# Hybrid attention and SSD mixer block with gated feed-forward layer

A Trainium2 kernel in Tile, and a series of changes to it. Each change is traced through the code, then its result is given.

The kernel projects 1072 token rows, runs pooling, convolution, SSD and attention branches through DRAM tiles, and then works through nine token tiles of output projection, residual and norm, each turned into `T` and `HT`. The feed-forward layer takes units 0 and 1 by ordinary products and units 2 to 21 by seven block products each; every product is three matmul passes over `F32R` high and low parts. Weight splits sit in a rotating list `places`, which `prep` pops and `used` refills two products later, while `h_steps` forms the activation differences in `HT`, `T` and `H2`. Activations and their differences go to `actd`, return through `act_more`, and the down products add into `res`, whose columns are turned, normalised and stored at the end. Data dependencies between engines, DMA completion and slot reuse are tracked by the framework in program order.

## The inputs

The reference program's inputs, by name, type and shape:

~~~text
x_prompt: float32 [1, 1024, 1024]
x_sample: float32 [1, 32, 1024]
cache_fox_k: float32 [1, 1, 256, 6, 64]
cache_fox_v: float32 [1, 1, 256, 6, 64]
cache_fox_logf: float32 [1, 1, 256, 6]
state_pool: float32 [1, 1, 15, 256]
state_conv: float32 [1, 1, 3, 640]
state_ssd: float32 [1, 1, 6, 64, 64]
meta_tokens: float32 [16, 1024]
ln_pre_mix: float32 [1, 1024]
ln_post_mix: float32 [1, 1024]
ln_pre_ffn: float32 [1, 1024]
ln_post_ffn: float32 [1, 1024]
w_in: float32 [1, 1024, 2444]
fox_f_bias: float32 [1, 6]
pool_w: float32 [1, 4, 64, 64]
pool_scale: float32 [1, 256]
conv_w: float32 [1, 4, 640]
conv_b: float32 [1, 640]
dt_bias: float32 [1, 6]
a_log: float32 [1, 6]
d_skip: float32 [1, 6]
ssd_norm: float32 [1, 384]
w_out: float32 [1, 1024, 1024]
w_gate: float32 [1, 1024, 2816]
w_up: float32 [1, 1024, 2816]
w_down: float32 [1, 2816, 1024]
~~~

## The kernel

This version passes the check below. Parts that the changes do not touch are left out, as marked.

~~~python
import math
from contextlib import ExitStack
import concourse.bass as bass
import concourse.tile as tile
from concourse import mybir
from concourse._compat import with_exitstack
F32 = mybir.dt.float32
F32R = mybir.dt.float32r
AF = mybir.ActivationFunctionType
ALU = mybir.AluOpType
PSUM = bass.MemoryType.PSUM
DRAM = bass.MemoryType.DRAM
P = 128
D = 1024
NK = 8
NT = 1072
NS = 32
NM = 16
PAST = 256
KEYS = PAST + NT
EPS = 1e-6
NFF = 22
BIG = 2.0 ** 100
TOFF = [0] + [48 + 128 * i for i in range(8)]
TROW = [48] + [128] * 8
CH = [(0, 304), (304, 384), (688, 384)]
MAXC = 384
F0 = 6
SFILL = 1000.0
TICK = (2700.0, 2450.0, 1700.0, 1450.0)
PASSES = ((0, 0), (0, 1), (1, 0))
CTILES = [(0, 1, 2), (3, 4, 5), (6, 7, 8)]
CHN = 528
PART = (slice(0, 272), slice(272, 528))
PIECES = [[(0, 16 * c, 16, 0)] + [(4 * c + 1 + i, 0, 128, 16 + 128 * i) for i in range(4)] for c in range(2)]
# ... lines 36 to 38 left out
def tile_hybrid_trunk(ctx: ExitStack, tc: tile.TileContext, a: dict):
    nc = tc.nc
    sync = nc.sync
    def hi_of(out, in_, scale=None):
        if scale is None:
            nc.scalar.activation(out, in_, AF.Copy)
        else:
            nc.scalar.activation(out, in_, AF.Copy, scale=scale)
    def lo_of(out, in_, hi):
        nc.vector.tensor_tensor(out=out, in0=in_, in1=hi.bitcast(F32), op=ALU.subtract)
    def lo_of_sbuf(out, in_, hi):
        nc.gpsimd.tensor_tensor(out=out, in0=in_, in1=hi.bitcast(F32), op=ALU.subtract)
    def mm(out, lhsT, rhs, start, stop):
        return nc.tensor.matmul(out, lhsT, rhs, start=start, stop=stop, skip_group_check=True)
    def rsqrt_of(out, ssq, n, tmp, ssq2=None):
        v, r2 = tmp
        gp = nc.gpsimd
        if ssq2 is None:
            gp.tensor_scalar(v, ssq, n * EPS, None, op0=ALU.add)
        else:
            gp.tensor_scalar(v, ssq, ssq2, n * EPS, op0=ALU.add, op1=ALU.add)
        gp.tensor_tensor(out=out, in0=v, in1=mhalf[: v.shape[0], : v.shape[1]], op=ALU.pow)
        if v.shape[1] == 1:
            gp.tensor_scalar(r2, out, out, v, op0=ALU.mult, op1=ALU.mult)
        else:
            gp.tensor_tensor(out=r2, in0=out, in1=out, op=ALU.mult)
            gp.tensor_tensor(out=r2, in0=r2, in1=v, op=ALU.mult)
        gp.tensor_scalar(r2, r2, -0.5 * n ** 0.5, 1.5 * n ** 0.5, op0=ALU.mult, op1=ALU.add)
        gp.tensor_tensor(out=out, in0=out, in1=r2, op=ALU.mult)
    PSB = {"mm": 2, "sm": 6, "s": 2, "t": 3, "o": 1}
    psM = tc.alloc_tile_pool(name="psM", bufs=1, space=PSUM)
    psp = [tc.alloc_tile_pool(name="psA", bufs=1, space=PSUM)]
    where = {"mm": psM}
    def new_psum(name):
        psp[0].release()
        psp[0] = tc.alloc_tile_pool(name=name, bufs=1, space=PSUM, reuse_waits="tile")
    def psum(tag, name):
        return where.get(tag, psp[0]).tile([P, 512], F32, tag=tag, bufs=PSB[tag], name=name)
    dr = ctx.enter_context(tc.tile_pool(name="dr", bufs=1, space=DRAM))
    G = ctx.enter_context(tc.tile_pool(name="G", bufs=1, side="left"))
    T = G.tile([P, 2, NK, NT], F32R, name="T")
    ident = G.tile([P, P], F32, name="ident")
    mhalf = G.tile([P, 16], F32, name="mhalf")
    nc.vector.memset(mhalf, -0.5)
    def rawtile(name):
        return G.tile([P, D], F32, tag="raw", bufs=4, name=name)
    qd = [dr.tile([2, P, NT], F32, name=f"qd{p}") for p in range(3)]
    kd = [dr.tile([2, P, KEYS], F32, name=f"kd{p}") for p in range(3)]
    vd = [dr.tile([KEYS, 2, 64, 2], F32, name=f"vd{p}") for p in range(3)]
    pd = dr.tile([2, 2, P, NT], F32, name="pd")
    sd = dr.tile([NT, 384], F32, name="sd")
    od = dr.tile([3, 2, P, NT], F32, name="od")
    rd = dr.tile([6, NT], F32, name="rd")
    cd = dr.tile([6, KEYS], F32, name="cd")
    ad = dr.tile([6, NT], F32, name="ad")
    totd = dr.tile([6, 10], F32, name="totd")
    x1d = dr.tile([NT, D], F32, name="x1d")
    ppd = dr.tile([NT, D], F32, name="ppd")
    small = G.tile([P, 24], F32, name="small")
# ... lines 98 to 100 left out
    t1s = G.tile([P, 2, 9], F32, name="t1s")
    nc.scalar.activation(t1s[:, 0, 0:1], mhalf[:, 0:1], AF.Tanh)
    WH = tc.alloc_tile_pool(name="WH", bufs=1, side="left")
    identr = WH.tile([P, P], F32R, name="identr")
    am = WH.tile([P, P], F32R, name="am")
    am0 = WH.tile([48, 304], F32R, name="am0")
    A0 = tc.alloc_tile_pool(name="A0", bufs=1, side="left")
    rbc = A0.tile([P, NT], F32, name="rbc")
    WK = tc.alloc_tile_pool(name="WK", bufs=1, side="left")
    A1 = tc.alloc_tile_pool(name="A1", bufs=1, side="right")
    gpre = A1.tile([P, NK], F32, name="gpre")
    rstd1 = A1.tile([P, 9], F32, name="rstd1")
    hr = A1.tile([P, 9], F32, name="hr")
    ssq1 = A1.tile([P, 9], F32, name="ssq1")
    t1 = A1.tile([P, 2, 9], F32, name="t1")
    fdt = A1.tile([P, 9, 12], F32, name="fdt")
    sp = A1.tile([P, 9, 12], F32, name="sp")
    ncs = A1.tile([P, 9, 6], F32, name="ncs")
    ecs = A1.tile([P, 9, 6], F32, name="ecs")
    dte = A1.tile([P, 9, 6], F32, name="dte")
    tots = A1.tile([P, 6, 10], F32, name="tots")
    etot = A1.tile([P, 10, 3], F32, name="etot")
    ZP = tc.alloc_tile_pool(name="ZP", bufs=1, side="right")
    zt = ZP.tile([P, 9, 384], F32, name="zt")
    WT = tc.alloc_tile_pool(name="WT", bufs=1, side="right")
    XS = tc.alloc_tile_pool(name="XS", bufs=1, side="right")
    pin = tc.keep_in_program_order
    def load_x(c, k2):
        c0, n = CH[c]
        raw = XS.tile([P, 2, MAXC], F32, tag="xraw", bufs=4, name=f"xr{c}_{k2}")
# ... lines 131 to 138 left out
    def row_scales(g):
        for t in CTILES[g]:
            R, o = TROW[t], TOFF[t]
            xt = XS.tile([P, D], F32, tag="xtok", bufs=3, name=f"xt{t}")
# ... lines 143 to 158 left out
    for k2 in range(4):
        load_x(0, k2)
        for k in (2 * k2, 2 * k2 + 1):
            raw = WT.tile([P, 396], F32, tag="wtraw", bufs=4, name=f"wzr{k}")
            sync.dma_start(raw, a["wz"][:, k])
            hl = WT.tile([P, 2, 396], F32R, tag="wthl", bufs=8, name=f"wzh{k}")
# ... lines 165 to 183 left out
    FREE_AT = {3: 0, 6: 1, 8: 2}
# ... lines 185 to 187 left out
    for t in range(9):
# ... lines 189 to 194 left out
        th = WT.tile([P, 384], F32, tag="th", bufs=2, name=f"th{t}")
# ... lines 196 to 201 left out
    def kweights(idx):
        raw = rawtile(f"wkr{idx}").rearrange("p (k c) -> p k c", k=NK)
        sync.dma_start(raw, a["wx"][idx])
        hl = WH.tile([P, 2, NK, P], F32R, tag="wkhl", bufs=2, name=f"wkh{idx}")
# ... lines 206 to 220 left out
    def allof(gen):
        for i, _ in enumerate(gen):
            if i == 22:
                while beside:
                    beside.pop(0)()
    def evac_ext(dst, pre):
        def f(ps, ci, c0, n):
            if c0 == 0:
# ... lines 229 to 234 left out
    XB = tc.alloc_tile_pool(name="XB", bufs=1, side="right")
    xbc = XB.tile([P, 5, NT], F32, name="xbc")
    state_p = XB.tile([P, 192], F32, name="state_p")
    state_s = XB.tile([P, 192], F32, name="state_s")
    sync.dma_start(state_s, a["stateT"])
    sync.dma_start(nrm, a["ssd_normT"])
    FD = tc.alloc_tile_pool(name="FD", bufs=1, side="right")
    sgn = FD.tile([P, 12], F32, name="sgn")
    nc.vector.memset(sgn[:, 0:6], -1.0)
    nc.vector.memset(sgn[:, 6:12], 1.0)
    bia = FD.tile([P, 12], F32, name="bia")
    sync.dma_start(bia[:, 0:6], a["fox_f_bias"].partition_broadcast(P))
    sync.dma_start(bia[:, 6:12], a["dt_bias"].partition_broadcast(P))
    def b9(ap):
        return ap.unsqueeze(1).to_broadcast([P, 9, ap.shape[-1]])
    w = FD.tile([P, 9, 12], F32, name="w")
    nc.vector.tensor_tensor(out=w, in0=fdt, in1=b9(bia), op=ALU.add)
    nc.vector.tensor_tensor(out=w, in0=w, in1=b9(sgn), op=ALU.mult)
    e1 = FD.tile([P, 9, 12], F32, name="e1")
    nc.vector.scalar_tensor_tensor(out=e1, in0=w, scalar=-1.0, in1=w, op0=ALU.mult, op1=ALU.min)
    nc.scalar.activation(e1, e1, AF.Exp)
    s1 = FD.tile([P, 9, 12], F32, name="s1")
# ... lines 257 to 259 left out
    s2 = FD.tile([P, 9, 12], F32, name="s2")
    nc.vector.tensor_mul(s2, s1, s1)
    pl = FD.tile([P, 9, 12], F32, name="pl")
# ... lines 263 to 268 left out
    na = FD.tile([P, 6], F32, name="na")
    sync.dma_start(na, a["a_log"].partition_broadcast(P))
    nc.scalar.activation(na, na, AF.Exp)
    f2 = FD.tile([P, 9, 38], F32, name="f2")
# ... lines 273 to 276 left out
    CV = tc.alloc_tile_pool(name="CV", bufs=1, side="right")
    EW = 30 + NT
    def cv_tile(tag, name):
        return CV.tile([P, EW], F32, tag=tag, bufs={"ext": 2, "cv": 4}[tag], name=name)
    pc = CV.tile([P, 2, 17], F32, name="pc")
    sync.dma_start(pc, a["c_pool"])
    psc = CV.tile([P, 2], F32, name="psc")
    sync.dma_start(psc, a["pool_scaleT"])
    pw = CV.tile([P, 2, P], F32, name="pw")
# ... lines 286 to 289 left out
    def pool_products(i, diff):
        for (d0, c0, n) in ((15, 0, 32), (62, 32, 272), (334, 304, 384), (718, 688, 384)):
            ps = psum("sm", f"pp{i}_{c0}")
            pin(mm(ps[:, :n], pw[:, i], diff[:, d0:d0 + n], True, True))
            po = WK.tile([P, 2, MAXC], F32R, tag="qkhl", bufs=3, name=f"po{i}_{c0}")
# ... lines 295 to 324 left out
    SI = FD.tile([38, KEYS], F32, name="SI")
    nc.gpsimd.memset(SI[:, :PAST], 0.0)
    cl = FD.tile([6, PAST], F32, name="cl")
# ... lines 328 to 336 left out
    lf = FD.tile([38, KEYS], F32, tag="neg", name="lf")[:6, :NT]
    nc.scalar.activation(lf, SI[0:6, PAST:], AF.Copy, scale=-1.0)
    sync.dma_start(a["o_logf"], lf)
    sm_ = FD.tile([38, KEYS], F32, tag="neg", name="scanm")
    sync.dma_start(sm_, a["c_scan"])
    SC = FD.tile([38, KEYS], F32, name="SC")
    nc.vector.tensor_tensor_scan(out=SC, data0=sm_, data1=SI, initial=0.0, op0=ALU.mult, op1=ALU.add)
    SCT = FD.tile([38, 10], F32, name="SCT")
# ... lines 345 to 349 left out
    ncl = FD.tile([38, KEYS], F32, tag="neg", name="ncl")[:6]
# ... lines 351 to 374 left out
    cw = CV.tile([P, 5, 5], F32, name="cw")
    sync.dma_start(cw, a["conv_wb"])
    nc.vector.tensor_scalar(cw, cw, 0.5, None, op0=ALU.mult)
    for i in range(5):
# ... lines 379 to 386 left out
        W = 3 + NT
# ... lines 388 to 402 left out
    def arrival(nbytes):
        queue[0] = max(queue[0], clock[0]) + nbytes / 330.0
        return queue[0] + LATE[0]
    def pause(ns):
        at = clock[0] + ns
        while clock[0] < at:
            yield
    vt_tag = ["sm"]
    RAWCOST = [1.0]
    hold = []
    LATE = [3000.0]
# ... lines 414 to 430 left out
    def whole(g):
        for _ in g:
            clock[0] += 1000.0
# ... lines 434 to 438 left out
    def qk_tile(name):
        return WK.tile([P, MAXC], F32, tag="qk", bufs=3, name=name)
    def hl_tile(name):
        return WK.tile([P, 2, MAXC], F32R, tag="qkhl", bufs=3, name=name)
    def split_out(src, dst, c0, n, nm):
        hl = hl_tile(f"hl{nm}")
        hi_of(hl[:, 0, :n], src)
# ... lines 446 to 448 left out
        sync.dma_start(dst[:, :, c0:c0 + n].rearrange("j p n -> p j n"), hl[:, :, :n].bitcast(F32))
    def v_rows(p, src, hl, tiles, row0):
        parts = [(R, [t for t in tiles if t[1] == R]) for R in (48, P)]
        views = []
# ... lines 453 to 520 left out
    WA = None
    wkh, Wo, given = {}, {}, {}
    def wh_tile(k, first=False):
        Wo[k] = WH.tile([P, 2, NK, P], F32R, tag="wkhl", bufs=2, name=f"wo{k}").rearrange("p j k c -> p j (k c)")
        rawq.insert(0 if first else len(rawq), out_weights(Wo[k], k))
    def early_loads(k):
        wh_tile(k, True)
        if k == 5:
            rawq.extend(late_ssd(u) for u in UN[:2])
    def weights_steps(idx):
# ... lines 531 to 535 left out
        hl = WH.tile([P, 2, NK, P], F32R, tag="wkhl", bufs=2, name=f"wkh{idx}")
# ... lines 537 to 541 left out
    QKV = [(j, p) for p in range(3) for j in range(3)]
    def widx(i):
        j, p = QKV[i]
        return 7 + p + 3 * j
# ... lines 546 to 584 left out
    SS = tc.alloc_tile_pool(name="SS", bufs=1, side="right")
    dsk = SS.tile([P, 384], F32, name="dsk")
    sync.dma_start(dsk, a["dskip_bc"].partition_broadcast(P))
    msr = SS.tile([P, P + 48], F32, name="msr")
    sync.dma_start(msr, a["c_smask"])
    def bc64(ap, R):
        return ap.unsqueeze(2).to_broadcast([R, ap.shape[1], 64])
    Ls = {}
    def ssd_load(t):
        R, o = TROW[t], TOFF[t]
        Ls[t] = SS.tile([P, 6, P], F32, tag="L", bufs=3, name=f"L{t}")
        sync.dma_start(Ls[t][:R, :, :R], ad[:, o:o + R].partition_broadcast(R))
    def ssd_mask(t):
        R = TROW[t]
# ... lines 599 to 601 left out
    def ssd_chunk(t):
        R, o = TROW[t], TOFF[t]
        L = Ls[t]
# ... lines 605 to 607 left out
        xb = SS.tile([P, 512], F32, tag="xb", bufs=2, name=f"xb{t}")
# ... lines 609 to 617 left out
        xd = SS.tile([P, 6, 64], F32, tag="xd", bufs=2, name=f"xd{t}")
        nc.gpsimd.tensor_tensor(out=xd[:R], in0=xs3, in1=bc64(sp[:R, t, 6:12], R), op=ALU.mult)
        xde = SS.tile([P, 6, 64], F32, tag="xde", bufs=2, name=f"xde{t}")
        nc.gpsimd.tensor_tensor(out=xde[:R], in0=xd[:R], in1=bc64(dte[:R, t], R), op=ALU.mult)
        M = SS.tile([P, 6, P], F32, tag="M", bufs=2, name=f"M{t}")
        def decay(g):
            for h in range(3 * g, 3 * g + 3):
                nc.scalar.activation(L[:R, h, :R], L[:R, h, :R], AF.Exp, bias=ncs[:R, t, h:h + 1])
# ... lines 626 to 633 left out
        y = SS.tile([P, 384], F32, tag="y", bufs=3, name=f"y{t}")
# ... lines 635 to 639 left out
        RO = 32 if t == 0 else P
# ... lines 641 to 646 left out
        yt = SS.tile([P, 6, 64], F32, tag="yt", bufs=2, name=f"yt{t}")
# ... lines 648 to 679 left out
    E_ = mybir.EngineType
# ... lines 681 to 708 left out
    HA = tc.alloc_tile_pool(name="HA", bufs=1, side="right")
    HB = tc.alloc_tile_pool(name="HB", bufs=1, side="right")
    AT = tc.alloc_tile_pool(name="AT", bufs=1, side="right")
    HW = 2 * KEYS + 2 * NT + 12 * P
    heads, ready = {}, {}
    def prep(h):
        pr, hb = h // 2, 64 * (h % 2)
        H = (HB if h % 2 else HA).tile([P, HW], F32R, tag="H", name=f"H{h}")
        K, Q, QL = H[:, :KEYS], H[:, KEYS:KEYS + NT], H[:64, KEYS + NT:KEYS + 2 * NT]
        bc = H[:, KEYS + 2 * NT:2 * KEYS + 2 * NT]
        V = H[:, 2 * KEYS + 2 * NT:HW - P].rearrange("p (t c) -> p t c", c=P)
        Vm = H[:, HW - P:]
        heads[h] = (Q, QL, K, V, Vm, bc)
        v = vd[pr][:, h % 2].rearrange("r d j -> r (d j)")
        hs = slice(hb, hb + 64)
        loads = [(K[:64], kd[pr][0, hs]), (Q[:64], qd[pr][0, hs]), (K[64:], kd[pr][1, hs]), (Q[64:], qd[pr][0, hs]),
                 (QL, qd[pr][1, hs]), (bc, cd[h].partition_broadcast(P)),
# ... lines 726 to 728 left out
        for i, (dst, src) in enumerate(loads):
            if len(dst.shape) == 2 and dst.shape[1] > 1024:
                m = dst.shape[1] // 2
                for s in (slice(0, m), slice(m, 2 * m)):
                    sync.dma_start(dst[:, s].bitcast(F32), src[:, s])
            else:
                sync.dma_start(dst.bitcast(F32), src)
            at = arrival(4 * P * (KEYS if i == 5 else NT if i == 9 else KEYS // 2))
            if i % 2:
                yield
        ready[h] = at
    UN = [(0,), (1, 2), (3, 4), (5, 6), (7, 8)]
    OCH = [(0, 304), (304, 256), (560, 256), (816, 256)]
    def late_pool(j):
        for s in (slice(0, NT // 2), slice(NT // 2, NT)):
            sync.dma_start(T[:, :, 3 + j, s].bitcast(F32), pd[j].rearrange("j p n -> p j n")[:, :, s])
        given["pool", j] = arrival(8 * P * NT)
    def late_ssd(ts_):
        R, o, n = TROW[ts_[0]], TOFF[ts_[0]], len(ts_)
        y = rawtile(f"sr{o}")[:, :384 * n].rearrange("p (t c) -> p t c", t=n)
        sync.dma_start(y[:R], sd[o:o + R * n].rearrange("(t p) c -> p t c", p=R))
        yield from pause(arrival(4 * P * 384 * n) - clock[0])
        for i, t in enumerate(ts_):
            nc.gpsimd.tensor_scalar(y[:R, i], y[:R, i], rstds[:R, t:t + 1], None, op0=ALU.mult)
        yield from pause(2000.0)
        while WA is None:
            yield
        for i, t in enumerate(ts_):
            o = TOFF[t]
            while hold:
                yield
            hold.append(t)
            ps = psum(vt_tag[0], f"sT{t}")
            for j in range(3):
                nc.tensor.transpose(ps[:, j * P:j * P + R], y[:R, i, j * P:(j + 1) * P], ident[:R, :R])
            yield
            v = ps[:, :384].rearrange("p (i r) -> p i r", i=3)[:, :, :R]
            hi_of(T[:, 0, 5:8, o:o + R], v)
            yield 0.5
            lo_of(T[:, 1, 5:8, o:o + R], v, T[:, 0, 5:8, o:o + R])
            hold.clear()
            given["ssd", t] = clock[0]
    def late_attn(pr, c0, n):
        cs = slice(c0, c0 + n)
        w = rawtile(f"or{pr}_{c0}")[:, :3 * n].rearrange("p (j n) -> p j n", j=3)
        x = w[:, 0]
        sync.dma_start(w[:, 0:2], od[pr].rearrange("h (d j) n -> (h d) j n", j=2)[:, :, cs])
        for h in range(2):
            sync.dma_start(w[64 * h:64 * h + 64, 2], rd[2 * pr + h, cs].partition_broadcast(64))
        yield from pause(arrival(4 * P * 3 * n) - clock[0])
        nc.gpsimd.tensor_tensor(out=x, in0=x, in1=w[:, 1], op=ALU.add)
        nc.gpsimd.tensor_tensor(out=x, in0=x, in1=w[:, 2], op=ALU.mult)
        yield from pause(5.0 * n + 1500.0)
        hi_of(T[:, 0, pr, cs], x)
        yield 0.5
        lo_of_sbuf(T[:, 1, pr, cs], x, T[:, 0, pr, cs])
        given["attn", pr, c0] = clock[0]
# ... lines 786 to 801 left out
    EARLY = (5, 6, 7)
    def partial_products():
# ... lines 804 to 810 left out
        for t in range(9):
# ... lines 812 to 815 left out
            st = WA.tile([P, D], F32, tag="pp", bufs=2, name=f"pp{t}")
# ... lines 817 to 829 left out
    PAD = P - NM
    SW = [PAD + 1040] * 4 + [PAD + NM + 4 * P] * 2
    Sring = [AT.tile([P, n], F32, name=f"S{i}") for i, n in enumerate(SW)]
    for Sf in Sring:
        nc.gpsimd.memset(Sf[:, :PAD], 0.0)
    def geom(t):
        return TROW[t], TOFF[t], (0 if t == 0 else PAST + NS), (304 if t == 0 else NM + P * t)
# ... lines 837 to 846 left out
    def place(t):
        free = [i for i in ring if SW[i] >= PAD + geom(t)[3]]
        return free[-1] if free else None
    def s_products(h, u, t, j, nch):
        Q, QL, K, V, Vm, bc = heads[h]
        R, o, k0, Lk = geom(t)
        if j == 0:
            st = AT.tile([P, 4], F32, tag="st", bufs=6, name=f"st{h}_{t}")
# ... lines 855 to 858 left out
            if t in (0, 1, 3, 5, 7):
                rows[h, u] = AT.tile([P, 2], F32, tag="rs", bufs=4, name=f"rs{h}_{u}")
# ... lines 861 to 899 left out
    def t_turn(h, u, g, ng):
        ps = psum("t", f"t{h}_{u}_{g}")
        PT = AT.tile([P, 2, 2, 256], F32R, tag="PT", bufs=3, name=f"PT{h}_{u}_{g}")
        if u == 0:
            PT = PT.rearrange("p a b c -> p (a b c)")[:, :288].rearrange("p (j b q) -> p j b q", j=2, b=3)
            S = tiles[h, 0][0][:, PAD:]
# ... lines 906 to 927 left out
    def o_products(h, u, g, ng):
# ... lines 929 to 932 left out
        PT = PTs.pop((h, u, g))
# ... lines 934 to 946 left out
    def o_out(h, u):
        po = po_of.pop((h, u))
        c0, nq = TOFF[UN[u][0]], (256 if u else 48)
        tmp = AT.tile([P, 256], F32, tag="otmp", bufs=3, name=f"ot{h}_{u}")
# ... lines 951 to 959 left out
    HX = None
    while ti < len(Tgroups) or tolo or toprod or toout or torec or later:
# ... lines 962 to 1035 left out
        if WA is None and not filler and headsdone >= 2 and not side:
            WK.release()
            A0.release()
            WA = tc.alloc_tile_pool(name="WA", bufs=1, side="left")
            Wo[7] = WA.tile([P, 2, D], F32R, name="wo7")
# ... lines 1041 to 1047 left out
        if headsdone >= 5 and HX is None:
            HX = HA.tile([P, HW], F32R, tag="H", name="HX")
# ... lines 1050 to 1065 left out
    psp[0] = tc.alloc_tile_pool(name="psC", bufs=1, space=PSUM, reuse_waits="tile")
# ... lines 1067 to 1069 left out
    FG = tc.alloc_tile_pool(name="FG", bufs=1, side="right")
    HT = FG.tile([P, 4, NK // 2 * CHN], F32, tag="ht", name="HT")
    C = tc.alloc_tile_pool(name="C", bufs=1, side="right")
    gpm = C.tile([P, D], F32, name="gpm")
    gpf = C.tile([P, D], F32, name="gpf")
    ct = {}
    def c_loads(t):
        R, o = TROW[t], TOFF[t]
        part = WA.tile([P, D], F32, tag="pp", bufs=2, name=f"cp{t}")
        sync.dma_start(part[:R], ppd[o:o + R])
        x1 = C.tile([P, D], F32, tag="cx1", bufs=3, name=f"cx1{t}")
        st = C.tile([P, 8], F32, tag="cst", bufs=3, name=f"cst{t}")
        ct[t] = [R, o, part, None, x1, st, []]
    def c_load_x(t):
        R, o = TROW[t], TOFF[t]
        ct[t][3] = xt = C.tile([P, D], F32, tag="cx", bufs=3, name=f"cx{t}")
        sync.dma_start(xt[:R], a["x"][o:o + R])
    def c_wait(t, ks):
        while not c_ready(t, ks):
            clock[0] += 400.0
            steps()
# ... lines 1091 to 1095 left out
    def c_products(t, n, ks):
        R, o, part, xt, x1, st, pss = ct[t]
        if ks[0] == 0:
            pss.append(psum("mm", f"wo{t}_{n}"))
        ps = pss[n]
        for k in ks:
            for j, (i0, i1) in enumerate(PASSES):
                mm(ps[:R], T[:, i0, k, o:o + R], Wo[k][:, i1, 512 * n:512 * n + 512],
                   k == 0 and j == 0, k == 4 and j == 2)
    def c_add(t, n):
        R, o, part, xt, x1, st, pss = ct[t]
        s = slice(512 * n, 512 * n + 512)
        nc.vector.tensor_tensor(out=x1[:R, s], in0=pss[n][:R], in1=part[:R, s], op=ALU.add)
        nc.scalar.activation(pss[n][:R], x1[:R, s], AF.Square, accum_out=st[:R, n:n + 1])
    def c_rstd(t, i):
        R, o, part, xt, x1, st, pss = ct[t]
        rsqrt_of(st[:R, i:i + 1], st[:R, 5 * i:5 * i + 1], D, (st[:R, 3:4], st[:R, 4:5]),
                 None if i else st[:R, 1:2])
# ... lines 1114 to 1118 left out
    def c_residual(t):
        R, o, part, xt, x1, st, pss = ct[t]
        nc.vector.tensor_tensor(out=x1[:R], in0=x1[:R], in1=xt[:R], op=ALU.add)
    def c_square(t):
        R, o, part, xt, x1, st, pss = ct[t]
        sync.dma_start(x1d[o:o + R], x1[:R])
        nc.scalar.activation(xt[:R], x1[:R], AF.Square, accum_out=st[:R, 5:6])
    actd = dr.tile([7, P, NFF // 2, CHN], F32, name="actd")
    wsd = dr.tile([NFF // 2, P, 2, D], F32, name="wsd")
    def c_turn(t, evac):
        xt, R = ct[t][3], (TROW[t] if t else NS)
        for b in range(2):
# ... lines 1131 to 1134 left out
            evac.append((t, b, ps))
    def h_block(q):
        return HT[:, q].rearrange("p (k n) -> p k n", k=4)
    def c_turned(t, b, ps):
        v = ps.rearrange("p (i r) -> p i r", i=4)
        for c in range(2):
            for (tt, r0, n, off) in PIECES[c]:
                if tt != t:
                    continue
                o, x = h_block(2 * b + c)[:, :, off:off + n], v[:, :, r0:r0 + n]
                if c == 0:
                    hi, lo = [T[:, j, 4 * b:4 * b + 4, off:off + n] for j in range(2)]
                    hi_of(hi, x)
                    lo_of(lo, x, hi)
                elif t == 8:
                    hi, lo = [t_slot(4 + 2 * b + j)[:, :, off:off + n] for j in range(2)]
                    hi_of(hi, x)
                    lo_of(lo, x, hi)
                nc.scalar.activation(o, x, AF.Copy)
    def c_parts(off, n):
        for b in range(2):
            x = h_block(2 * b + 1)[:, :, off:off + n]
            split(*[t_slot(4 + 2 * b + j)[:, :, off:off + n] for j in range(2)], x)
        c_diffs(off, n)
    def c_diffs(off, n):
        b11, b12, b22 = [h_block(q)[:, :, off:off + n] for q in (0, 1, 3)]
        dv.tensor_tensor(out=b11, in0=b12, in1=b11, op=SUB)
        dv.tensor_tensor(out=b12, in0=b22, in1=b12, op=SUB)
    SUB, ADD = ALU.subtract, ALU.add
    dv = nc.vector
    def split(hi, lo, raw, eng=None):
        hi_of(hi, raw)
        (eng or dv).tensor_tensor(out=lo, in0=raw, in1=hi.bitcast(F32), op=SUB)
    SLOT = NK // 2 * CHN
    H2 = [None]
    def t_slot(m):
        return T[:, m % 2, 4 * (m // 2 % 2):4 * (m // 2 % 2) + 4, CHN * (m // 4):CHN * (m // 4) + CHN]
    def h_slot(i, j):
        m = 2 * SLOTS7.index(i) + j
        return t_slot(m) if m < 8 else H2[0][:, m - 8].rearrange("p (k n) -> p k n", k=4)
    def h_steps():
        t1, t3, b21, b22 = [h_block(q) for q in range(4)]
        c_diffs(400, 128)
        yield
        for k in range(0, 4, 2):
            split(h_slot(7, 0)[:, k:k + 2], h_slot(7, 1)[:, k:k + 2], t3[:, k:k + 2])
        yield
        yield
        for k in range(4):
            t2 = scr[:, CHN * (k % 2):CHN * (k % 2) + CHN]
            dv.tensor_tensor(out=t2, in0=b22[:, k], in1=t1[:, k], op=SUB)
            split(h_slot(6, 0)[:, k], h_slot(6, 1)[:, k], t2)
            dv.tensor_tensor(out=b21[:, k], in0=b21[:, k], in1=t2, op=SUB)
            yield
        for i, raw in ((4, b21), (5, t1)):
            for k in range(0, 4, 2):
                split(h_slot(i, 0)[:, k:k + 2], h_slot(i, 1)[:, k:k + 2], raw[:, k:k + 2])
            yield
    def c_steps(n=1):
        for _ in range(n):
            clock[0] += 3600.0
            steps()
    nc.scalar.activation(t1s[:, 0, 0:1], mhalf[:, 0:1], AF.Silu)
    c_loads(0)
    c_load_x(0)
# ... lines 1200 to 1208 left out
    def c_norms(t):
        if 0 <= t - 2 < 9:
            c_scale(t - 2, 1)
        if 0 <= t - 1 < 9:
            c_scale(t - 1, 0)
            c_residual(t - 1)
            c_square(t - 1)
            c_rstd(t - 1, 1)
    def c_turns(t):
        turned = []
        c_turn(t, turned)
        for e in turned:
            c_turned(*e)
    NP = NFF // 2
# ... lines 1223 to 1228 left out
    def load_gu(u):
        R = [rawtile(f"rg{u}_{j}").rearrange("p (a c) -> p a c", a=2) for j in range(2)]
        for j in range(2):
            sync.dma_start(R[j], a["wgu"][u, :, 8 * j:8 * j + 8].rearrange("p (a k) c -> p a (k c)", a=2))
        return R[0][:, 0], R[0][:, 1], R[1][:, 0], R[1][:, 1]
# ... lines 1234 to 1244 left out
    def prep():
        kind, u, i = it = items[at["prep"]]
        at["prep"] += 1
        w = W[it] = places.pop(0)
        hi, lo = w[:, 0], w[:, 1]
        tt = dv.tensor_tensor
        if kind == "wd":
            split(hi, lo, raws[it])
            at["raw"] += u % 2 or u == NP - 1
            return
        if i < 0:
# ... lines 1256 to 1258 left out
            return
        if i == 1 and u + 1 < NFF:
            raws[kind, u + 1] = load_gu(u + 1)
        a11, a12, a21, a22 = raws[kind, u]
        t = scr[:, CHN * (u % 2):CHN * (u % 2) + 512]
# ... lines 1264 to 1267 left out
        if i == (7 if u > 2 else 6):
            tt(out=a12, in0=a12, in1=t, op=SUB)
        elif i == 4:
            tt(out=a21, in0=a21, in1=a22, op=ADD)
    def block_sums(u, n):
        a11, a12, a21, a22 = raws["gu", u]
        if n == 0:
            dv.tensor_tensor(out=a11, in0=a11, in1=a21, op=SUB)
        else:
            dv.tensor_tensor(out=scr[:, CHN * (u % 2):CHN * (u % 2) + 512], in0=a22, in1=a11, op=SUB)
    wd_tiles = [(i, p) for i in ORDER7 for p in range(0, NP, 2)]
    def prep_more(most=2):
        while True:
            if at["prep"] >= items.index(("wd", 0, 1)) - 1:
                while at["load"] < min(at["raw"] + 3, len(wd_tiles)):
                    load_wd(*wd_tiles[at["load"]])
                    at["load"] += 1
            if at["prep"] == len(items) or not places or most == 0:
                break
            prep()
            most -= 1
    last_used, once = [], []
    def used(w):
        last_used.append(w)
        if len(last_used) > 2:
            w = last_used.pop(0)
            if not any(w is x for x in once):
                places.append(w)
    def sum_steps(n, tile_of):
        p, c = n // 2, slice(256 * (n % 2), 256 * (n % 2) + 256)
        r = tile_of(f"ws{n}")
        for e in range(2):
            v = a["wd"][P * (2 * p + e):P * (2 * p + e + 1)].rearrange("p (h c) -> p h c", h=2)
            sync.dma_start(r[:, e], v[:, :, c])
        yield
        a11, a21, a12, a22 = r[:, 0, 0], r[:, 0, 1], r[:, 1, 0], r[:, 1, 1]
        dv.tensor_tensor(out=a11, in0=a11, in1=a21, op=SUB)
        dv.tensor_tensor(out=a21, in0=a21, in1=a22, op=ADD)
        yield
        dv.tensor_tensor(out=a22, in0=a22, in1=a11, op=SUB)
        dv.tensor_tensor(out=a12, in0=a12, in1=a22, op=SUB)
        yield
        for e in range(2):
            sync.dma_start(wsd[p, :, e].rearrange("p (h c) -> p h c", h=2)[:, :, c], r[:, e])
        yield
    def sums_in_unit(f, i, h):
        n = f - ((i, h) in ((1, 0), (2, 0)))
        if (i, h) in ((6, 1), (3, 0), (1, 0), (2, 0)) and 2 <= n < NFF:
            if n not in sums:
                sums[n] = sum_steps(n - 2, lambda nm: E.tile([P, 2, 2, 256], F32, tag="ws", bufs=1, name=nm))
# ... lines 1318 to 1322 left out
        if (i, h) == (2, 0) and later:
            later.pop(0)(1)
        if (i, h) == (2, 1) and latest:
            latest[0](0)
        if (i, h) == (6, 0) and latest:
            latest[0](1)
        if (i, h) == (7, 0) and latest:
            latest.pop(0)(2)
    for t in range(9):
        ks = (3, 4) if t < 2 else (0, 1, 2, 3, 4)
# ... lines 1333 to 1339 left out
        c_products(t, 1, ks)
        c_add(t, 1)
        c_rstd(t, 0)
        if t > 1:
            c_turns(t - 2)
# ... lines 1345 to 1349 left out
        if t in (5, 6):
            raws["gu", t - 5] = load_gu(t - 5)
    while rawq or rawlive:
        clock[0] += 400.0
        steps()
# ... lines 1355 to 1359 left out
    FW = tc.alloc_tile_pool(name="FW", bufs=1, side="left")
    scr = FW.tile([P, 2 * CHN], F32, name="scr")
    m1, u2, u3, g0 = [FW.tile([P, CHN], F32, name=f"m{i}") for i in range(4)]
    E = tc.alloc_tile_pool(name="E", bufs=1, side="left")
    wx = E.tile([P, 2, 512], F32R, name="wx")
    HD = HA.tile([P, HW], F32R, tag="H", name="HD")
    places += [HD[:, 1024 * k:1024 * k + 1024].rearrange("p (j c) -> p j c", j=2) for k in range(6)] + [wx]
    once.append(wx)
    turns = [0]
    def part_psums(nm):
        turns[0] += 1
        return [psum(("mm", "sm")[turns[0] % 2], f"{nm}_{h}") for h in range(2)]
    APLACE = {0: (0, 0), 1: (0, 1), 2: (0, 2), 5: (0, 3), 6: (1, 0), 7: (1, 1), 4: (1, 2), 3: (1, 3)}
    AROW = {1: 0, 2: 1, 5: 2, 6: 3, 7: 4, 4: 5, 3: 6}
    def act_out(p, i):
        q, s = APLACE[i]
        return HT[:, 2 * (p % 2) + 1 - q if p else 1 + 2 * q, CHN * s:CHN * s + CHN]
    def classic(f, q, ps, c, last):
        w = W["gu", f, -(2 * q[0] + q[1] + 1)]
        for h in range(2):
            s = PART[h]
            n = s.stop - s.start
            for k in range(4):
                for j, (i0, i1) in enumerate(PASSES):
                    o = t_slot(4 * c + 2 * q[1] + i1)
                    mm(ps[h][:, :n], w[:, i0, k * P:(k + 1) * P], o[:, k, s],
                       q[1] == 0 and k == 0 and j == 0, last and k == 3 and j == 2)
        if c:
            used(W.pop(("gu", f, -(2 * q[0] + q[1] + 1))))
    def classic_out(out, gate, up):
        for h in range(2):
            s = PART[h]
            n = s.stop - s.start
            nc.scalar.activation(g0[:, s], gate[h][:, :n], AF.Silu)
            dv.tensor_tensor(out=out[:, s], in0=g0[:, s], in1=up[h][:, :n], op=ALU.mult)
    def gu_early(f, m1, g0, between):
        X = part_psums(f"gx{f}")
        gu_product(f, 1, X, True, lambda h, ps: nc.scalar.activation(m1[:, PART[h]], ps, AF.Copy), between)
        gu_product(f, 2, X, False, lambda h, ps: nc.scalar.activation(g0[:, PART[h]], ps, AF.Silu), between)
# ... lines 1399 to 1411 left out
    def gu_rest(f, m1, g0, between):
        p, e = f // 2, f % 2
        def plus(out, other):
            return lambda h, ps: dv.tensor_tensor(out=out[:, PART[h]], in0=ps, in1=other[:, PART[h]], op=ADD)
        Y = part_psums(f"gy{f}")
        gu_product(f, 6, Y, True, plus(u2, m1), between)
        gu_product(f, 7, Y, False, plus(u3, m1), between)
        b0 = act_out(p, 2 if e else 1)
        b1 = act_out(p, 3 if e else 0)
        gu_product(f, 4, Y, False, plus(m1, m1), between)
        Z = part_psums(f"gz{f}")
        def between5():
            dv.tensor_tensor(out=b0, in0=g0, in1=m1, op=ALU.mult)
            between()
        gu_product(f, 5, Z, True, plus(u3, u3), between5)
        def products(n):
            if n == 0:
                nc.scalar.activation(u2, u2, AF.Silu)
            else:
                dv.tensor_tensor(out=b1, in0=u2, in1=u3, op=ALU.mult)
                latest.append(differences)
        def differences(n):
            b12, b11, b21, t1, t2, t3, t4, b22 = [act_out(p, i) for i in (0, 1, 2, 5, 6, 7, 4, 3)]
            if not e:
                if n == 0:
                    dv.tensor_tensor(out=t1, in0=b12, in1=b11, op=SUB)
            elif n == 0:
                dv.tensor_tensor(out=t2, in0=b22, in1=t1, op=SUB)
            elif n == 1:
                dv.tensor_tensor(out=t3, in0=b22, in1=b12, op=SUB)
            else:
                dv.tensor_tensor(out=t4, in0=b21, in1=t2, op=SUB)
                for q, r0, s0, n in ((0, 0, 1, 3), (1, 3, 0, 4)):
                    nc.gpsimd.dma_start(actd[r0:r0 + n, :, p].rearrange("s p n -> p s n"),
                                        HT[:, 2 * (p % 2) + 1 - q, CHN * s0:CHN * (s0 + n)].rearrange(
                                            "p (s n) -> p s n", n=CHN))
        gu_product(f, 3, Z, False, plus(u2, u2), between)
        later.append(products)
    acts, act_raw, act = [(i, p) for i in ORDER7 for p in range(NP)], {}, {}
    aat = {"load": 0, "prep": 0, "used": 0}
    def act_load():
        i, p = it = acts[aat["load"]]
        n = aat["load"] % 8
        aat["load"] += 1
        act_raw[it] = HT[:, 2 + n // 4, CHN * (n % 4):CHN * (n % 4) + CHN]
        sync.dma_start(act_raw[it], actd[AROW[i], :, p])
    def act_more(ahead=5):
        if aat["prep"] < len(acts) and aat["prep"] - aat["used"] < 16:
            n = aat["prep"] % 16
            it = acts[aat["prep"]]
            while aat["load"] <= aat["prep"]:
                act_load()
            aat["prep"] += 1
            act[it] = t_slot(n // 2)[:, 2 * (n % 2):2 * (n % 2) + 2]
            split(act[it][:, 0], act[it][:, 1], act_raw[it])
        while aat["load"] < min(aat["prep"] + ahead, len(acts)):
            act_load()
# ... lines 1469 to 1472 left out
    def bank(j, h, nm):
        return psp[0].tile([P, 512], F32, tag="de"[j // 2], bufs=4, name=nm)[:, PART[h].start - 272 * h:PART[h].stop - 272 * h]
    def down_out(i, j, h, ps):
        def plus(o, x):
            dv.tensor_tensor(out=res[:, o, j, PART[h]], in0=ps, in1=res[:, x, j, PART[h]], op=ADD)
# ... lines 1478 to 1481 left out
    RES = ((1, 0), (3, 2))
    def down_product(i, between):
        ps = {(j, h): bank(j, h, f"dn{i}_{j}_{h}") for j in range(4) for h in range(2)}
        for p in range(NP):
            w, o = W.pop(("wd", p, i)), act.pop((i, p))
            for j in range(4):
                for h in range(2):
                    down_mm(ps[j, h], w, o, j, h, p == 0, p == NP - 1)
                    if p == NP - 1:
                        down_out(i, j, h, ps[j, h])
            used(w)
            aat["used"] += 1
            between()
    def down_last(between):
        for h in range(2):
            ps = [psp[0].tile([P, 512], F32, tag="d", bufs=4, name=f"dl{j}_{h}")[:, :(272, 256)[h]] for j in range(4)]
            for p in range(NP):
                w, o = W["wd", p, 3], act[3, p]
                for j in range(4):
                    down_mm(ps[j], w, o, j, h, p == 0, p == NP - 1)
                    if p == NP - 1:
                        down_out(3, j, h, ps[j])
                between()
    ex, fin = {}, {}
    def final_load(t):
        n = len(ex) % 4
        ex[t] = x1 = HT[:, n // 2, D * (n % 2):D * (n % 2) + D]
        R, o = (P, TOFF[t]) if t else (NS, 0)
        sync.dma_start(x1[:R], x1d[o:o + R])
    def final_turn(t):
        R = P if t else NS
        ps = [psp[0].tile([P, 512], F32, tag="e", bufs=4, name=f"eT{t}_{b}")[:R] for b in range(2)]
        st = est[t][:R]
        yt = rawtile(f"ey{t}")[:R]
        fin[t] = ps, st, yt
        if t:
            c, off = (t - 1) // 4, 16 + 128 * ((t - 1) % 4)
            sums = lambda b, j: res[:, RES[b][c], j, off:off + R]
        else:
            for b in range(2):
                for c in range(2):
                    nc.scalar.activation(smp[:, 4 * b:4 * b + 4, 16 * c:16 * c + 16], res[:, RES[b][c], :, :16], AF.Copy)
            sums = lambda b, j: smp[:, 4 * b + j]
        for b in range(2):
            for j in range(4):
                nc.tensor.transpose(ps[b][:, j * P:(j + 1) * P], sums(b, j), ident)
            nc.scalar.activation(yt[:, 512 * b:512 * b + 512], ps[b], AF.Square, accum_out=st[:, b:b + 1])
        rsqrt_of(st[:, 2:3], st[:, 0:1], D, (st[:, 3:4], st[:, 4:5]), st[:, 1:2])
    def final_out(t):
        ps, st, yt = fin.pop(t)
        R = P if t else NS
        for b in range(2):
            h = slice(512 * b, 512 * b + 512)
            dv.scalar_tensor_tensor(out=yt[:, h], in0=ps[b], scalar=st[:, 2:3], in1=gpo[:R, h],
                                    op0=ALU.mult, op1=ALU.mult)
            dv.tensor_tensor(out=yt[:, h], in0=yt[:, h], in1=ex[t][:R, h], op=ADD)
            dst = a["o_yp"][(t - 1) * P:t * P] if t else a["o_ys"]
            sync.dma_start(dst[:, h], yt[:, h])
    H2pool = [None]
    hgen = h_steps()
    sums, later, latest = {}, [], []
    def first_units():
# ... lines 1544 to 1567 left out
        FX = tc.alloc_tile_pool(name="FX", bufs=1, side="right")
        H2pool[0] = FX
        H2[0] = FX.tile([P, 6, SLOT], F32R, name="H2")
        w8 = H2[0][:, 5, :1024].rearrange("p (j c) -> p j c", j=2)
        places.append(w8)
        once.append(w8)
        prep()
        up = rows(1, 1, 0)
        classic_out(u2, gate, up)
        nc.gpsimd.dma_start(actd[1, :, 0], u2)
        ps = {(f, r): part_psums(f"gd{f}_{r}") for f in range(2) for r in range(2)}
        b12, t1, t2, t3, t4, b22 = [act_out(0, i) for i in (0, 5, 6, 7, 4, 3)]
        for m in range(2):
            for f in range(2):
                for r in range(2):
                    classic(f, (r, m), ps[f, r], 1, m == 1)
                    if m and r:
                        classic_out((b12, b22)[f], ps[f, 0], ps[f, 1])
                        if f == 0:
                            dv.tensor_tensor(out=t1, in0=b12, in1=m1, op=SUB)
                    next(hgen)
                    prep_more()
        dv.tensor_tensor(out=t2, in0=b22, in1=t1, op=SUB)
        dv.tensor_tensor(out=t3, in0=b22, in1=b12, op=SUB)
        dv.tensor_tensor(out=t4, in0=u2, in1=t2, op=SUB)
        nc.gpsimd.dma_start(actd[2, :, 0], t1)
        nc.gpsimd.dma_start(actd[3:7, :, 0].rearrange("s p n -> p s n"),
                            HT[:, 3].rearrange("p (s n) -> p s n", n=CHN))
    first_units()
    E.release()
    E = tc.alloc_tile_pool(name="E", bufs=1, side="left")
    def unit_between():
        next(hgen, None)
        prep_more()
    def end_between():
        prep_more()
        act_more(4)
    for f in range(2, NFF):
        gu_early(f, m1, g0, unit_between)
        gu_rest(f, m1, g0, prep_more if f < NFF - 1 else end_between)
        if f == NFF - 2:
            for _ in range(4):
                act_load()
    later[0](0)
    later.pop(0)(1)
    for n in range(3):
        latest[0](n)
    for _ in sums[NFF - 1]:
        pass
    FX = H2pool[0]
    FX.release()
    E.release()
    FW.release()
    psp[0].release()
    psp[0] = tc.alloc_tile_pool(name="psE", bufs=1, space=PSUM, reuse_waits="tile")
    DP = tc.alloc_tile_pool(name="DP", bufs=1, side="right")
    res = DP.tile([P, 4, 4, CHN], F32, name="res")
    W2 = DP.tile([P, 6, 2, 512], F32R, name="W2")
    gpo = DP.tile([P, D], F32, name="gpo")
    smp = DP.tile([P, NK, NS], F32, name="smp")
    est = [DP.tile([P, 8], F32, name=f"est{i}") for i in range(9)]
    places += [W2[:, k] for k in range(6)]
    sync.dma_start(gpo, a["ln_post_ffn"].partition_broadcast(P))
    def raw_sums(nm):
        return rawtile(nm).rearrange("p (e h c) -> p e h c", e=2, h=2)
    late = [sum_steps(n, raw_sums) for n in (2 * NP - 2, 2 * NP - 1)]
    dstep = [0]
    def down_between():
        prep_more()
        act_more()
        n = dstep[0]
        dstep[0] += 1
# ... lines 1640 to 1645 left out
    TURN = {2: 1, 4: 2, 6: 3, 8: 4, 14: 5, 17: 6, 20: 0}
    def last_between():
        s = step[0]
        step[0] += 1
        prep_more()
        act_more()
        if s == 0:
            for t in (1, 2, 3, 4):
                final_load(t)
        if s in TURN:
            final_turn(TURN[s])
        if s - 3 in TURN:
            final_out(TURN[s - 3])
            n = len(ex)
            if n < 9:
                final_load((1, 2, 3, 4, 5, 6, 0, 7, 8)[n])
    places += last_used
    prep_more(4)
    down_last(last_between)
    final_turn(7)
    final_out(0)
    final_turn(8)
    final_load(7) if 7 not in ex else None
    final_load(8) if 8 not in ex else None
    final_out(7)
    final_out(8)
    order.__exit__(None, None, None)
    DP.release()
    FG.release()
    HA.release()
    psp[0].release()
def _layout(inp):
    import numpy as np
# ... lines 1679 to 1683 left out
    d["x"] = c(x)
    d["xT"] = c(x.T.reshape(NK, P, NT).transpose(1, 0, 2))
    d["g_pre"] = c(one("ln_pre_mix").reshape(NK, P).T)
    w = one("w_in")
# ... lines 1688 to 1740 left out
_OUT = {
# ... lines 1742 to 1759 left out
def kernel(**inputs):
# ... lines 1761 to 1765 left out
    for name, v in lay.items():
        arrays[f"in_{name}_dram"] = v
        aps[name] = nc.dram_tensor(f"in_{name}_dram", v.shape, F32, kind="ExternalInput").ap()
    for name, shape in _OUT.items():
        aps[name] = nc.dram_tensor(f"out_{name}_dram", shape, F32, kind="ExternalOutput").ap()
# ... lines 1771 to 1775 left out
~~~

## The check

Each version is built for the chip and then run in the instruction-level simulator with its race detector on. The run must end, and the outputs must be finite and agree with the reference within bounds. A version can fail by a data race (a PSUM bank conflict among them), a semaphore race, a deadlock, NaN or inf, wrong values, a read of memory that it has not written, or a refusal by the build. The simulator fills memory that was never written with NaN and refuses most reads of bytes that still belong to an earlier tile. Tile gives a tile its slot at its first write; tiles of one tag take their slots in the order in which the code first writes them, while other ready work may be reordered; a deadlock over slots is found when the kernel is built.

## Change 1, to the kernel above

~~~diff
--- before.py
+++ after.py
@@ -727,12 +727,7 @@
                  (Vm, v[PAST + 48 - P:PAST + 48]),
                  (V[:, 3:], v[PAST + 48:].rearrange("(t p) c -> p t c", p=P))]
         for i, (dst, src) in enumerate(loads):
-            if len(dst.shape) == 2 and dst.shape[1] > 1024:
-                m = dst.shape[1] // 2
-                for s in (slice(0, m), slice(m, 2 * m)):
-                    sync.dma_start(dst[:, s].bitcast(F32), src[:, s])
-            else:
-                sync.dma_start(dst.bitcast(F32), src)
+            sync.dma_start(dst.bitcast(F32), src)
             at = arrival(4 * P * (KEYS if i == 5 else NT if i == 9 else KEYS // 2))
             if i % 2:
                 yield
@@ -740,8 +735,7 @@
     UN = [(0,), (1, 2), (3, 4), (5, 6), (7, 8)]
     OCH = [(0, 304), (304, 256), (560, 256), (816, 256)]
     def late_pool(j):
-        for s in (slice(0, NT // 2), slice(NT // 2, NT)):
-            sync.dma_start(T[:, :, 3 + j, s].bitcast(F32), pd[j].rearrange("j p n -> p j n")[:, :, s])
+        sync.dma_start(T[:, :, 3 + j].bitcast(F32), pd[j].rearrange("j p n -> p j n"))
         given["pool", j] = arrival(8 * P * NT)
     def late_ssd(ts_):
         R, o, n = TROW[ts_[0]], TOFF[ts_[0]], len(ts_)
@@ -1260,12 +1254,12 @@
         if i == 1 and u + 1 < NFF:
             raws[kind, u + 1] = load_gu(u + 1)
         a11, a12, a21, a22 = raws[kind, u]
-        t = scr[:, CHN * (u % 2):CHN * (u % 2) + 512]
+        t = scr[:, CHN * (u % 2):CHN * (u % 2) + 512] if i in (6, 7) else None
         if i == 6 and u < 3:
             block_sums(u, 0)
             block_sums(u, 1)
         split(hi, lo, {1: a11, 2: a12, 3: a12, 4: a22, 5: a21, 6: t, 7: a11}[i])
-        if i == (7 if u > 2 else 6):
+        if i == 7:
             tt(out=a12, in0=a12, in1=t, op=SUB)
         elif i == 4:
             tt(out=a21, in0=a21, in1=a22, op=ADD)
~~~

The change merges the halved loads in the head `prep` and in `late_pool` into single DMAs, forms `t` only for `i` 6 or 7, and subtracts it from `a12` at `i == 7` for every `u`. Two things are to be checked: whether each merged DMA moves exactly the elements of its two halves, and whether the `scr` half behind `t` keeps its block sum until that subtraction.

The halved destinations are 1328 or 1072 columns wide. With m = 664 or 536 the two slices name every column once, so one full DMA moves the same elements; `late_pool` is the same case. The loads hold.

For `u` = 2, the first unit with seven products, preparing item 6 puts `t` into `scr[:, 0:512]`. `h_steps` writes its `t2` for `k` = 0 and 2 into `scr[:, 0:528]`. Eight weights of units 0 and 1 fill six `HD` places, then `wx` and `w8`, the last for `rows(1, 1, 0)`. `used` holds two back, so passes 3, 4 and 5 of the loop in `first_units` each return one `HD` place, and `prep_more` fills them with items 1, 2 and 6 of unit 2.

Item 7 has no place yet. Pass 6 calls `next(hgen)` before `prep_more`; this sixth step is `k` = 2 and overwrites the half. At `i == 7`, `tt(out=a12, in0=a12, in1=t, op=SUB)` subtracts an activation difference from a weight. Item 3 splits that `a12`, product 3 adds it into `u2`, and `o_yp` and `o_ys` are wrong.

Verdict: it gives wrong values.

Result: the version gave wrong values.

~~~text
output 0 (1, 1024, 1024): relative error 5.333e-01 (under 2e-2 is asked for); farthest at (0, 732, 410): -5.200397491455078 for 1.1418170928955078
output 1 (1, 32, 1024): relative error 5.367e-01 (under 2e-2 is asked for); farthest at (0, 23, 935): 4.041267395019531 for -1.1926016807556152
output 2 (1, 1, 1040, 6, 64): relative error 6.361e-07 (under 2e-2 is asked for); farthest at (0, 0, 896, 5, 16): 3.184877634048462 for 3.1848702430725098
output 3 (1, 1, 1040, 6, 64): relative error 6.345e-07 (under 2e-2 is asked for); farthest at (0, 0, 160, 2, 9): 2.464148998260498 for 2.4641425609588623
output 4 (1, 1, 1040, 6): relative error 1.014e-06 (under 2e-2 is asked for); farthest at (0, 0, 423, 3): -2.3789455890655518 for -2.378950357437134
[cut]
~~~

## Change 2, to the kernel above

This one passes the check and is taken as given; a later change starts from it.

~~~diff
--- before.py
+++ after.py
@@ -727,12 +727,7 @@
                  (Vm, v[PAST + 48 - P:PAST + 48]),
                  (V[:, 3:], v[PAST + 48:].rearrange("(t p) c -> p t c", p=P))]
         for i, (dst, src) in enumerate(loads):
-            if len(dst.shape) == 2 and dst.shape[1] > 1024:
-                m = dst.shape[1] // 2
-                for s in (slice(0, m), slice(m, 2 * m)):
-                    sync.dma_start(dst[:, s].bitcast(F32), src[:, s])
-            else:
-                sync.dma_start(dst.bitcast(F32), src)
+            sync.dma_start(dst.bitcast(F32), src)
             at = arrival(4 * P * (KEYS if i == 5 else NT if i == 9 else KEYS // 2))
             if i % 2:
                 yield
@@ -740,8 +735,7 @@
     UN = [(0,), (1, 2), (3, 4), (5, 6), (7, 8)]
     OCH = [(0, 304), (304, 256), (560, 256), (816, 256)]
     def late_pool(j):
-        for s in (slice(0, NT // 2), slice(NT // 2, NT)):
-            sync.dma_start(T[:, :, 3 + j, s].bitcast(F32), pd[j].rearrange("j p n -> p j n")[:, :, s])
+        sync.dma_start(T[:, :, 3 + j].bitcast(F32), pd[j].rearrange("j p n -> p j n"))
         given["pool", j] = arrival(8 * P * NT)
     def late_ssd(ts_):
         R, o, n = TROW[ts_[0]], TOFF[ts_[0]], len(ts_)
@@ -1527,6 +1521,32 @@
                 nc.tensor.transpose(ps[b][:, j * P:(j + 1) * P], sums(b, j), ident)
             nc.scalar.activation(yt[:, 512 * b:512 * b + 512], ps[b], AF.Square, accum_out=st[:, b:b + 1])
         rsqrt_of(st[:, 2:3], st[:, 0:1], D, (st[:, 3:4], st[:, 4:5]), st[:, 1:2])
+    def half_turn(t, b):
+        if t not in fin:
+            fin[t] = ([psp[0].tile([P, 512], F32, tag="e", bufs=4, name=f"eT{t}_{k}") for k in range(2)],
+                      est[t], rawtile(f"ey{t}"))
+        ps, st, yt = fin[t]
+        h = slice(512 * b, 512 * b + 512)
+        off = 16 + 128 * (t - 5)
+        for j in range(4):
+            nc.tensor.transpose(ps[b][:, j * P:(j + 1) * P], res[:, RES[b][1], j, off:off + P], ident)
+        nc.scalar.activation(fsq, ps[b], AF.Square, accum_out=st[:, b:b + 1])
+        dv.tensor_tensor(out=yt[:, h], in0=ps[b], in1=gpo[:, h], op=ALU.mult)
+    def half_sum(t):
+        st = est[t]
+        dv.tensor_scalar(st[:, 3:4], st[:, 0:1], st[:, 1:2], D * EPS, op0=ALU.add, op1=ALU.add)
+        nc.gpsimd.tensor_tensor(out=st[:, 2:3], in0=st[:, 3:4], in1=mhalf[:, :1], op=ALU.pow)
+    def half_outs(t):
+        ps, st, yt = fin.pop(t)
+        y, v, r2 = st[:, 2:3], st[:, 3:4], st[:, 4:5]
+        dv.tensor_scalar(r2, y, y, v, op0=ALU.mult, op1=ALU.mult)
+        dv.tensor_scalar(r2, r2, -0.5 * D ** 0.5, 1.5 * D ** 0.5, op0=ALU.mult, op1=ALU.add)
+        dv.tensor_tensor(out=y, in0=y, in1=r2, op=ALU.mult)
+        for b in (1, 0):
+            h = slice(512 * b, 512 * b + 512)
+            dv.scalar_tensor_tensor(out=yt[:, h], in0=yt[:, h], scalar=st[:, 2:3], in1=ex[t][:, h],
+                                    op0=ALU.mult, op1=ADD)
+            sync.dma_start(a["o_yp"][(t - 1) * P:t * P][:, h], yt[:, h])
     def final_out(t):
         ps, st, yt = fin.pop(t)
         R = P if t else NS
@@ -1625,6 +1645,7 @@
     W2 = DP.tile([P, 6, 2, 512], F32R, name="W2")
     gpo = DP.tile([P, D], F32, name="gpo")
     smp = DP.tile([P, NK, NS], F32, name="smp")
+    fsq = DP.tile([P, 512], F32, name="fsq")
     est = [DP.tile([P, 8], F32, name=f"est{i}") for i in range(9)]
     places += [W2[:, k] for k in range(6)]
     sync.dma_start(gpo, a["ln_post_ffn"].partition_broadcast(P))
~~~

## Change 3, on top of change 2

~~~diff
--- before.py
+++ after.py
@@ -1664,7 +1664,8 @@
     for i in ORDER7[:6]:
         down_product(i, down_between)
     step = [0]
-    TURN = {2: 1, 4: 2, 6: 3, 8: 4, 14: 5, 17: 6, 20: 0}
+    TURN = {0: 1, 2: 2, 5: 3, 7: 4, 12: 0, 13: 5, 16: 6}
+    OUT = {3: 1, 5: 2, 8: 3, 10: 4, 14: 0, 16: 5, 18: 6}
     def last_between():
         s = step[0]
         step[0] += 1
@@ -1673,23 +1674,23 @@
         if s == 0:
             for t in (1, 2, 3, 4):
                 final_load(t)
+        if s in OUT:
+            final_out(OUT[s])
+            n = len(ex)
+            if n < 9:
+                final_load((1, 2, 3, 4, 0, 5, 6, 7, 8)[n])
         if s in TURN:
             final_turn(TURN[s])
-        if s - 3 in TURN:
-            final_out(TURN[s - 3])
-            n = len(ex)
-            if n < 9:
-                final_load((1, 2, 3, 4, 5, 6, 0, 7, 8)[n])
+        if s in (18, 20):
+            half_turn(7 + (s == 20), 1)
     places += last_used
     prep_more(4)
     down_last(last_between)
-    final_turn(7)
-    final_out(0)
-    final_turn(8)
-    final_load(7) if 7 not in ex else None
-    final_load(8) if 8 not in ex else None
-    final_out(7)
-    final_out(8)
+    for t in (7, 8):
+        half_turn(t, 0)
+        half_sum(t)
+    for t in (7, 8):
+        half_outs(t)
     order.__exit__(None, None, None)
     DP.release()
     FG.release()
~~~

The change reschedules the final tiles with a new `TURN` and an `OUT` table, and finishes tiles 7 and 8 through `half_turn`, `half_sum` and `half_outs`. Two things are to be checked: whether the `res` columns each turn reads are complete at its step, those of `half_turn(t, 1)` included, and whether the "e" banks are freed in the order of their tiles' first writes.

`down_last` calls `last_between` at steps 0 to 10 for `h` = 0 and 11 to 21 for `h` = 1, and in it `down_out` runs only before steps 10 and 21. Tiles 1 to 4 at steps 0 to 7 see the `res` that steps 2 to 8 saw in the version it starts from. Tiles 0, 5 and 6 use columns below 272, finished before step 10. `half_turn(t, 1)` reads block 2, `RES[1][1]`. The last product is 3, which in this seven-product scheme enters only the row 0, column 1 output, as `gu_rest` adds it to `u2` alone; that is block 0, read by `half_turn(t, 0)` after `down_last`.

Tag "e" has four banks. Turns 1 and 2 take four; out 1 and out 2 precede turn 3 at step 5. Outs 3 and 4 precede turns 0 and 5, and outs 0 and 5 precede turn 6. Out 6 at step 18 comes before the first write of tile 7's bank. The closing four half banks fit, and `half_sum` writes columns 2 and 3 before `half_outs` reads them.

Verdict: it passes the check.

Result: the version passed the check.

## Change 4, to the kernel above

This one passes the check and is taken as given; a later change starts from it.

~~~diff
--- before.py
+++ after.py
@@ -727,12 +727,7 @@
                  (Vm, v[PAST + 48 - P:PAST + 48]),
                  (V[:, 3:], v[PAST + 48:].rearrange("(t p) c -> p t c", p=P))]
         for i, (dst, src) in enumerate(loads):
-            if len(dst.shape) == 2 and dst.shape[1] > 1024:
-                m = dst.shape[1] // 2
-                for s in (slice(0, m), slice(m, 2 * m)):
-                    sync.dma_start(dst[:, s].bitcast(F32), src[:, s])
-            else:
-                sync.dma_start(dst.bitcast(F32), src)
+            sync.dma_start(dst.bitcast(F32), src)
             at = arrival(4 * P * (KEYS if i == 5 else NT if i == 9 else KEYS // 2))
             if i % 2:
                 yield
@@ -740,8 +735,7 @@
     UN = [(0,), (1, 2), (3, 4), (5, 6), (7, 8)]
     OCH = [(0, 304), (304, 256), (560, 256), (816, 256)]
     def late_pool(j):
-        for s in (slice(0, NT // 2), slice(NT // 2, NT)):
-            sync.dma_start(T[:, :, 3 + j, s].bitcast(F32), pd[j].rearrange("j p n -> p j n")[:, :, s])
+        sync.dma_start(T[:, :, 3 + j].bitcast(F32), pd[j].rearrange("j p n -> p j n"))
         given["pool", j] = arrival(8 * P * NT)
     def late_ssd(ts_):
         R, o, n = TROW[ts_[0]], TOFF[ts_[0]], len(ts_)
@@ -1625,6 +1619,7 @@
     W2 = DP.tile([P, 6, 2, 512], F32R, name="W2")
     gpo = DP.tile([P, D], F32, name="gpo")
     smp = DP.tile([P, NK, NS], F32, name="smp")
+    fsq = DP.tile([P, 512], F32, name="fsq")
     est = [DP.tile([P, 8], F32, name=f"est{i}") for i in range(9)]
     places += [W2[:, k] for k in range(6)]
     sync.dma_start(gpo, a["ln_post_ffn"].partition_broadcast(P))
~~~

## Change 5, on top of change 4

This one passes the check and is taken as given; later changes start from it.

~~~diff
--- before.py
+++ after.py
@@ -1619,7 +1619,6 @@
     W2 = DP.tile([P, 6, 2, 512], F32R, name="W2")
     gpo = DP.tile([P, D], F32, name="gpo")
     smp = DP.tile([P, NK, NS], F32, name="smp")
-    fsq = DP.tile([P, 512], F32, name="fsq")
     est = [DP.tile([P, 8], F32, name=f"est{i}") for i in range(9)]
     places += [W2[:, k] for k in range(6)]
     sync.dma_start(gpo, a["ln_post_ffn"].partition_broadcast(P))
~~~

## Change 6, on top of change 5

~~~diff
--- before.py
+++ after.py
@@ -1284,9 +1284,7 @@
     def used(w):
         last_used.append(w)
         if len(last_used) > 2:
-            w = last_used.pop(0)
-            if not any(w is x for x in once):
-                places.append(w)
+            places.append(last_used.pop(0))
     def sum_steps(n, tile_of):
         p, c = n // 2, slice(256 * (n % 2), 256 * (n % 2) + 256)
         r = tile_of(f"ws{n}")
@@ -1331,6 +1329,8 @@
         c_norms(t)
         c_steps()
         c_add(t, 0)
+        if t > 1:
+            c_turns(t - 2)
         c_products(t, 1, ks)
         c_add(t, 1)
         c_rstd(t, 0)
~~~

The change lets `used` return every place, those in `once` included, to `places`, and adds a `c_turns(t - 2)` call before the second `c_products`, keeping the later one. Two things are to be checked: whether turning a tile twice leaves `T`, `HT` and the PSUM slots right, and whether `wx` and `w8` are never written as places after their bytes serve another purpose.

Both turns of tile t - 2 read the same `xt`, which no printed line between them writes, so `T` and `HT` get equal values twice. The `T` columns written end at 16 + 128 * (t - 2), below `TOFF[t]` = 48 + 128 * (t - 1) that `c_products` reads. `c_turned` empties each PSUM tile within its call.

`wx` is 4,096 bytes in the first `E`. `G`, `HA`, `FG`, `FX` and `FW` hold at least 208,232 bytes of about 212,992 usable (the Trainium skill's page "SBUF — State Buffer"), so 4,760 remain. The second `E` holds `ws`, also 4,096, and must take the bytes of `wx`.

`used` now appends `wx` to `places`, and it rotates through units and "wd" products. The first write of `ws` waits for the last matmul on `wx`. That matmul comes late in the "wd" products, behind those on block sums. All but the last two sums are stored in `wsd` by `sum_steps` from `ws`, which has no slot. The circle is closed and the build stops. `w8` has a second fault: its rotation overwrites and outlives `H2`.

Verdict: it deadlocks.

Result: the version deadlocked.

~~~text
DeadlockException: Deadlock detected!
  line 1765, in kernel: with tile.TileContext(nc) as tc:
~~~

## Change 7, on top of change 5

~~~diff
--- before.py
+++ after.py
@@ -1334,8 +1334,6 @@
         c_products(t, 1, ks)
         c_add(t, 1)
         c_rstd(t, 0)
-        if t > 1:
-            c_turns(t - 2)
         c_steps()
         if t == 1:
             rawq += [late_attn(2, *OCH[3])]
@@ -1358,7 +1356,6 @@
     wx = E.tile([P, 2, 512], F32R, name="wx")
     HD = HA.tile([P, HW], F32R, tag="H", name="HD")
     places += [HD[:, 1024 * k:1024 * k + 1024].rearrange("p (j c) -> p j c", j=2) for k in range(6)] + [wx]
-    once.append(wx)
     turns = [0]
     def part_psums(nm):
         turns[0] += 1
~~~

The change removes the `c_turns(t - 2)` call from the loop over `t` and the `once.append(wx)` line. Two things are to be checked: whether every tile's columns of `T` and `HT` are still written by a turn before the products and differences read them, and whether `wx` is never handed out by `places` after `E` is released.

The removed `c_turns(t - 2)` turned tiles 0 to 6, for `t` = 2 to 8. Without it `c_turned` does not write their columns of `HT`, and `T` keeps mixer values in those of tiles 0 to 4, while `c_diffs(400, 128)` in `h_steps` reads tile 4's columns of `h_block(0)`. That is a real fault, but it shows only when instructions run; slots are settled earlier, at the build.

`wx` lies in the first `E`, 4,096 bytes per partition. `G`, `HA`, `FG`, `FX` and `FW` take at least 208,232 of about 212,992 usable bytes (the Trainium skill's page "SBUF — State Buffer"). The 4,760 left hold one such tile, so `ws` of the second `E`, also 4,096, needs the slot of `wx`.

With `wx` out of `once`, `used` appends it to `places` after its product, and `prep` pops it again, unit after unit and into the "wd" items. Its slot is freed by its last matmul there. Those products stand behind weights made of block sums, which `sum_steps` writes to `wsd`, all but the last two from `ws`. `ws` waits for `wx`, and the last use of `wx` waits for `ws`: a deadlock.

Verdict: it deadlocks.

Result: the version deadlocked.

~~~text
DeadlockException: Deadlock detected!
  line 1762, in kernel: with tile.TileContext(nc) as tc:
~~~
